# A change to a kernel

A Trainium2 kernel in raw Bass. Each change is traced through the code before it is run; then its result is given, and at the end why.

## The inputs

From the reference program:

~~~python
D_MODEL = 1024
BATCH = 1
SEQ = 256
DEPTH = 2
DEC_BATCH = 8
DEC_SEQ = 8
PAST_LEN = 2048
PAGE_SIZE = 128
D_A = D_MODEL // 2
H_A = 4
HD_A = D_A // H_A
CHUNK = 128
D_B = D_MODEL // 2
H_B = 8
BH_B = D_B // H_B
CONV_W = 4
LRU_C = 8.0
D_C = D_MODEL // 2
HG_C = 16
G_C = D_C // HG_C
P_STATE = 64
N_BRANCH = 3
D_BR = D_MODEL // 2
IN_COLS = 2 * D_A + 2 * D_B + D_C + N_BRANCH * D_MODEL
D_FF = 11 * D_MODEL // 4
N_EXPERTS = 8
TOP_K = 2
D_EXP = D_FF // 2
N_DENSE = (DEPTH + 1) // 2
N_MOE = DEPTH // 2
EPS = 1e-6
kernel_name = 'hybrid_gmlp_rglru_s5_decoder_step'
F32 = jnp.float32
~~~

The reference program's inputs, by name, type and shape:

~~~text
x_prompt: float32 [1, 256, 1024]
x_sample: float32 [8, 8, 1024]
state_conv_b: float32 [2, 8, 3, 512]
state_lru_b: float32 [2, 8, 512]
state_s5_re: float32 [2, 8, 32, 64]
state_s5_im: float32 [2, 8, 32, 64]
norm_mix_g: float32 [2, 1024]
w_in: float32 [2, 1024, 5632]
b_gate: float32 [2, 3072]
a_ln_g: float32 [2, 512]
a_ln_b: float32 [2, 512]
a_ws: float32 [2, 4, 128, 128]
a_bs: float32 [2, 4, 128]
b_conv_w: float32 [2, 4, 512]
b_conv_b: float32 [2, 512]
b_wa: float32 [2, 8, 64, 64]
b_ba: float32 [2, 512]
b_wx: float32 [2, 8, 64, 64]
b_bx: float32 [2, 512]
b_lam: float32 [2, 512]
c_lam_re: float32 [2, 32, 64]
c_lam_im: float32 [2, 32, 64]
c_log_dt: float32 [2, 32]
c_b_re: float32 [2, 32, 64, 16]
c_b_im: float32 [2, 32, 64, 16]
c_c_re: float32 [2, 32, 16, 64]
c_c_im: float32 [2, 32, 16, 64]
c_d: float32 [2, 512]
c_glu_w: float32 [2, 512, 512]
c_glu_b: float32 [2, 512]
w_branch: float32 [2, 3, 512, 1024]
w_out: float32 [2, 1024, 1024]
norm_ffn_g: float32 [2, 1024]
ffn_w_gate: float32 [1, 1024, 2816]
ffn_w_up: float32 [1, 1024, 2816]
ffn_w_down: float32 [1, 2816, 1024]
moe_router_w: float32 [1, 1024, 8]
moe_router_b: float32 [1, 8]
moe_w_gate: float32 [1, 8, 1024, 1408]
moe_w_up: float32 [1, 8, 1024, 1408]
moe_w_down: float32 [1, 8, 1408, 1024]
final_norm_g: float32 [1024]
~~~

## The kernel

This version passes the check below. Parts that the changes do not touch are left out, as marked.

~~~python
from contextlib import ExitStack
import concourse.bass as bass
from concourse import mybir
ALU = mybir.AluOpType
ACT = mybir.ActivationFunctionType
F32 = mybir.dt.float32
F32R = mybir.dt.float32r
AX_X = mybir.AxisListType.X
P = 128
D, DEPTH, SEQ, NSEQ, TS = 1024, 2, 256, 8, 8
T = SEQ + NSEQ * TS
KD = D // P
# ... lines 13 to 18 left out
NST = 16
SLOT_N = 24
HG = 16
LC, NCH = TS, T // TS
NP = SEQ // LC
ST_TRANS, ST_K, ST_U, ST_INJECT, ST_T, ST_Y, ST_Z, ST_GLU = 1, 3, 5, 7, 9, 12, 17, 20
NEXP = 8
FT = 11
# ... lines 27 to 34 left out
UNIT_G, UNIT_A, UNIT_V = 2 * FT + KD, FT, FT + KD
SLOTS = 128
# ... lines 37 to 68 left out
class Ring:
    def __init__(self, banks):
        self.banks, self.n, self.drained, self.of = banks, 0, {}, {}
    def take(self, key):
        b = self.n % self.banks
        self.of[key] = (b, self.n, self.drained.get(b, 0))
# ... lines 75 to 77 left out
        self.of[key] = self.n
# ... lines 79 to 83 left out
        self.chunks, self.order = {}, []
        self.loads = {"split": [], "whole": []}
        self.split, self.reader = {}, {}
# ... lines 87 to 110 left out
        self.split[key] = self.n_split
# ... lines 112 to 176 left out
def build(nc, x_in, small_in, final_in, router_in, rb_in, pl_in, rows_in, w_in, w_br, w_glu, w_wo, w_gu, w_dn, w_moe,
# ... lines 178 to 180 left out
    with ExitStack() as ctx:
        at = [-(-nc.sbuf_base // 32) * 32]
        def sb(name, shape, dt=F32, where=None):
            size = 4
            for w in shape[1:]:
                size *= w
            t = nc.alloc_sbuf_tensor_at(name, shape, dt, offset=at[0] if where is None else where)
            if where is None:
                at[0] += -(-size // 32) * 32
            return t
        def sem(name):
            return ctx.enter_context(nc.semaphore(name))
# ... lines 193 to 206 left out
        eye = sb("eye", [P, HG])
        restart = sb("restart", [P, NP])
        eps = sb("eps", [P, 1])
        steps = sb("steps", [P, NP + LC + 1])
# ... lines 211 to 213 left out
        sp_at = at[0]
        sp = sb("sp", [P, 22, DEPTH * NST])
        zr_at = at[0]
        zr = sb("zr", [P, 2, NST // 2, NP])
        kp = sb("kp", [P, KB, LC, HG], where=at[0] - 2048)
# ... lines 219 to 223 left out
        powers_at = at[0]
        E = sb("E", [P, 2, DEPTH * NST, NP])
        up = sb("up", [P, 2, DEPTH * NST, LC + 1])
        powers_end = at[0]
        pl_at = at[0]
# ... lines 229 to 234 stand in the diff
        w_at = at[0]
        w_hi = [sb(f"w_hi{i}", [P, CHUNK], F32R) for i in range(SPLIT)]
        w_lo = [sb(f"w_lo{i}", [P, CHUNK], F32R) for i in range(SPLIT)]
        th_at = at[0]
# ... lines 239 to 244 left out
        s5_last_at = at[0]
# ... lines 246 to 248 left out
        e_at = at[0]
        toep = sb("toep", [P, 2 * NST, P])
        b_t = sb("b_t", [P, 2, NST, P], where=e_at)
        xbuf = sb("xbuf", [P, KB, XB])
        at[0] = e_at + 22528
        mix_at = at[0]
        mix = sb("mix", [P, 7936])
        bbar = sb("bbar", [P, 2, NST, 2 * HG], where=whole_at)
        bcomp = [sb(f"bcomp{c}", [P, NST, HG], where=whole_at + 4096 + 1024 * c) for c in range(2)]
        ln_rows = sb("ln_rows", [P, 2, DB], where=mix_at + 4 * 3840)
        uc = sb("uc", [P, KB, LC, NCH], where=mix_at)
        zy = sb("zy", [P, KB, 8 * NCH], where=mix_at)
        squares = [sb("squares0", [P, KD, T], where=mix_at), sb("squares1", [P, KD, T], where=mix_at + 4 * 12 * T)]
        y_fin = sb("y_fin", [P, KD, T], where=mix_at + 4 * 2560)
        acc_at = at[0]
        acc = sb("acc", [P, KD, T])
        bpow = sb("bpow", [P, 2, NST // 2, LC * HG], where=acc_at)
        cpow = sb("cpow", [P, 2, NST, (LC + 1) * HG])
        sx = sb("sx", [P, 2, NST, NCH])
        cross = sb("cross", [P, NST // 2, (LC + 1) * HG], where=at[0] - 5120)
        assert at[0] - acc_at == 33792
        def part(name, tile, k=KB):
            return sb(name, [P, k, T], F32R, where=mix_at + 4 * T * tile)
        ya_hi, ya_lo = part("ya_hi", 4), part("ya_lo", 8)
        yb_hi, yb_lo = sb("yb_hi", [P, KB, T], F32R, where=mix_at + 4 * 6656), part("yb_lo", 12)
        yc_hi, yc_lo = part("yc_hi", 0), part("yc_lo", 16)
        glu_t = sb("glu_t", [P, KB, T], where=mix_at + 4 * 4 * T)
        yc = sb("yc", [P, KB, T], where=mix_at + 4 * 8 * T)
        acc_hi, acc_lo = part("acc_hi", 4, KD), sb("acc_lo", [P, KD, T], F32R, where=acc_at)
        def over(name, shape, dt, where):
            size = 4 * shape[1] * (shape[2] if len(shape) > 2 else 1)
            return sb(name, shape, dt, where), where + -(-size // 32) * 32
        uraw, cur = [], e_at
        for i in range(URAW - 1):
            t, cur = over(f"uraw{i}", [P, UCHUNK], F32, cur)
            uraw.append(t)
# ... lines 285 to 290 stand in the diff
        cur, uw_hi, uw_lo = acc_at, [], []
        for i in range(SPLIT):
# ... lines 293 to 296 left out
        assert cur <= at[0] <= nc.sbuf_usable_end, (cur, at[0], nc.sbuf_usable_end)
        cur, mraw, mw_hi, mw_lo = e_at, [None] * MRAW, [None] * MSPLIT, [None] * MSPLIT
        mraw[0], cur = over("mraw0", [P, MCHUNK], F32, cur)
        sq_fin = sb("sq_fin", [P, KD, T], where=e_at)
        mraw[1], cur = over("mraw1", [P, MCHUNK], F32, cur)
        assert cur <= mix_at
        x_hi, cur = sb("x_hi", [P, KD, 2, SLOTS], F32R, powers_at), powers_at + 16 * KD // 2 * SLOTS
        scat, cur = over("scat", [P, T], F32R, cur)
        assert cur <= powers_end
# ... lines 306 to 310 left out
        assert cur <= acc_at
# ... lines 312 to 314 left out
        assert cur <= at[0]
# ... lines 316 to 318 left out
        assert cur <= hn_at + 8 * KD * T
# ... lines 320 to 325 left out
        before, cur = over("before", [P, P], F32, cur)
# ... lines 327 to 335 left out
        assert cur <= th_at
        x_lo = [sb(f"x_lo{q}", [P, 2, 2, SLOTS], F32R, where)
                for q, where in enumerate((cur, cur + 16 * SLOTS, sp_at, zr_at))]
        assert cur + 32 * SLOTS <= s5_last_at
# ... lines 340 to 345 stand in the diff
        a_bank, v_bank, y_bank = bank[0:3], bank[3:5], bank[7]
        y_banks = (bank[7], bank[5], bank[6], bank[7])
# ... lines 348 to 353 left out
        accf = acc[:, :, :].rearrange("p k t -> p (k t)")
        lru_a, lru_d = tiles(accf, 0), tiles(accf, KB * T)
        n_ph = DEPTH * NST * (NP + LC + 1)
        phase, turns_n = (cpow[:, c, :, :].rearrange("p s n -> p (s n)")[:, 512:512 + n_ph].rearrange("p (n j) -> p n j", j=NP + LC + 1)
                          for c in range(2))
        mag = sx[:, 0, :, :].rearrange("p s n -> p (s n)")[:, 0:DEPTH * NST * (LC + 1)].rearrange("p (n j) -> p n j", j=LC + 1)
        def sm(name, l, i=0, n=1, t=None):
            return (small if t is None else t)[:, l, SM[name] + i:SM[name] + i + n]
        def mat(name, n, **kw):
            return pl[:, PL[name]:PL[name] + n]
        def cst(row, l, i=0, n=NST):
            return sp[:, row, l * NST + i:l * NST + i + n]
        (R_DT, R_X, R_TH, R_M, R_Y, R_R, R_N, R_SH, R_SN, R_C1, R_CS, R_AR, R_AI, R_NR, R_CR, R_CI, R_T, R_T2,
# ... lines 367 to 376 left out
        layer_loaded, ln_loaded = sem("layer_loaded"), sem("ln_loaded")
        const_ready = sem("const_ready")
        layer_prepared = sem("layer_prepared")
        power_ready, bpow_ready, cpow_ready = sem("power_ready"), sem("bpow_ready"), sem("cpow_ready")
        turned_full, turned_free = sem("turned_full"), sem("turned_free")
# ... lines 382 to 388 left out
        act_done = sem("act_done")
        pool_done = sem("pool_done")
# ... lines 391 to 396 stand in the diff
        x_ready = sem("x_ready")
# ... lines 398 to 400 left out
        bbar_ready = sem("bbar_ready")
# ... lines 402 to 473 left out
        def rounds(engine, round_, ahead=None, again=None):
            most = round_(0)
            if most is None:
# ... lines 477 to 483 left out
                    again()
# ... lines 485 to 490 stand in the diff
                    slot, _, freed = plan.chunks[key]
# ... lines 492 to 510 left out
                if l == 0:
                    s0 = plan.split[("unit", l)]
                    with sync.Fori(0, N_UNITS) as u:
                        for g in range(UNIT_G):
                            sync.wait_ge(lo_ready, s0 + g + 1 - URAW + UNIT_G * u)
# ... lines 516 to 520 left out
            def item(p, e, u, it, last):
                for c in range(N_CHUNK):
                    sync.wait_ge(lo_ready, parted(it, c - MRAW))
                    if c in (2, 3):
                        sync.wait_ge(v_full, V.of[("wo", 1, KD - 1)][1] + 1)
# ... lines 526 to 536 left out
        def _(pool):
            n = [0]
            def chain(ins):
                n[0] += 1
                ins.then_inc(pool_done, 1)
                pool.wait_ge(pool_done, n[0])
            def load_layer(l):
                pool.dma_start(pl[:, :], pl_in[l]).then_inc(layer_loaded, 16)
                pool.dma_start(bs_row[:, :], rows_in[l, 2:3].to_broadcast([P, DB])).then_inc(layer_loaded, 16)
            def load_ln(l):
                for r in range(2):
                    pool.dma_start(ln_rows[:, r, :], rows_in[l, r:r + 1].to_broadcast([P, DB])).then_inc(ln_loaded, 16)
# ... lines 549 to 565 left out
            chain(pool.tensor_copy(steps[:, NP:NP + LC + 1], steps[:, 0:LC + 1]))
            pool.tensor_scalar(steps[:, 0:NP], steps[:, 0:NP], float(LC), None, ALU.mult).then_inc(steps_ready, 1)
# ... lines 568 to 572 left out
            pool.dma_start(rb[:, :], rb_in.to_broadcast([P, NEXP])).then_inc(small_loaded, 16)
            gap = (LC - 1) * HG
            none = cpow[:, 0, :, :].rearrange("p s n -> p (s n)")[:, 0:KB * gap].rearrange("p (k n) -> p k n", k=KB)
# ... lines 576 to 578 left out
            pool.memset(bbar[:, :, :, :], 0.0).then_inc(bbar_clear, 1)
# ... lines 580 to 583 left out
            while w < LC:
                top = mag[:, :, w:w + 1].to_broadcast([P, DEPTH * NST, w])
                chain(pool.tensor_tensor(mag[:, :, w + 1:2 * w + 1], mag[:, :, 1:w + 1], top, ALU.mult))
                w *= 2
            pool.tensor_copy(sp[:, R_R8], mag[:, :, LC]).then_inc(decay_powers, 1)
            for l in range(DEPTH):
# ... lines 590 to 595 stand in the diff
                    chain(pool.tensor_tensor(c[:, :, 0], c[:, :, 0], c[:, :, 1], ALU.add))
                    pool.tensor_scalar(c[:, :, 1], c[:, :, 0], -1.0, None, ALU.mult).then_inc(c_ready, 1)
                ws = mat("ws", 512).rearrange("p (h t) -> p h t", h=H_A)
                pool.affine_select(out=ws, in_=ws, compare_op=ALU.is_ge, fill=0.0, base=0,
                                   pattern=[[0, H_A], [1, P]], channel_multiplier=-1).then_inc(layer_prepared, 1)
                wss = mat("ws_s", 256).rearrange("p (h t) -> p h t", h=H_A)
# ... lines 602 to 610 stand in the diff
                chain(pool.tensor_tensor(ah0[:, 0], h0r, ar, ALU.mult))
                chain(pool.tensor_tensor(ah_t[:, :, :], h0i, ai, ALU.mult))
                chain(pool.tensor_tensor(ah0[:, 0], ah0[:, 0], ah_t[:, :, :], ALU.subtract))
# ... lines 614 to 627 stand in the diff
                                  u_dram[l, :, :, :, t].rearrange("g h k c -> h k g c")).then_inc(u_loaded, 16)
                pool.wait_ge(v_ready, l + 1)
                pool.dma_start(va_out[l], v_tok[64:128, 2, :]).then_inc(va_stored, 16)
                pool.wait_ge(a_free, A.of[("xb", l, KB - 1)][1] + 1)
# ... lines 632 to 639 left out
                pool.sem_inc(ends_read, 1)
                pool.wait_ge(k_written, 16 * (l + 1))
                pool.wait_ge(states_full, 2 * (l + 1))
                for t in range(LC):
                    p0, n0 = HG * (LC - 1 - t), HG * (LC - 1 - t)
                    pool.dma_start(toep[p0:p0 + HG].rearrange("p (k g) n -> p k g n", k=KB),
                                  k_dram[l, :, :, :, n0:n0 + P].rearrange("g h k n -> h k g n")).then_inc(toep_loaded, 16)
# ... lines 647 to 652 left out
                for g in range(8):
                    pool.dma_start(zc[HG * g:HG * g + HG].rearrange("p k (t c) -> p k t c", t=LC),
# ... lines 655 to 665 left out
        def _(act):
            n = [0]
            def chain(ins):
                n[0] += 1
                ins.then_inc(act_done, 1)
                act.wait_ge(act_done, n[0])
# ... lines 672 to 675 left out
            def split(l, upto):
                while todo and plan.split[todo[0]] <= first[l] + upto and todo[0][1] == l:
                    key = todo.pop(0)
                    g = plan.split[key]
                    slot, loads, _ = plan.chunks[key]
                    act.wait_ge(landed[slot], loads)
                    reader = plan.reader.get(g - SPLIT)
                    if reader:
                        act.wait_ge(count_of[reader[0]], reader[1])
                    act.activation(w_hi[g % SPLIT][:, :], raw[slot][:, :], ACT.Copy).then_inc(hi_ready, 1)
# ... lines 686 to 690 left out
            def unit_high(u, g):
# ... lines 692 to 694 left out
                act.wait_ge(ulanded[g % URAW], uloads(g) + 16 * (UNIT_G // URAW) * u)
                act.wait_ge(*u_reader(0, g - SPLIT, u))
                act.activation(unit_ring(u, g)[0][:, 0:w], uraw[g % URAW][:, 0:w], ACT.Copy).then_inc(hi_ready, 1)
            def norm(key, r, between=None):
                for k in range(KD if r < 2 * DEPTH else 0):
                    if r:
                        act.wait_ge(x_ready, 8 * (r - 1) + k + 1)
# ... lines 702 to 707 stand in the diff
                act.activation(warm[:, r // 2:r // 2 + 1], eps[:, :], ACT.Sqrt)
                if r:
                    act.wait_ge(hn_ready, 8 * r)
                act.activation(rs[:, :], evac(key, P, T), ACT.Sqrt, bias=eps[:, :], scale=1.0 / D).then_inc(a_free, 1)
                if between:
                    between()
# ... lines 714 to 717 left out
            def phases(m):
                if m == 1:
                    act.wait_ge(phase_ready, 1)
                    act.activation(E[:, 1], phase[:, :, 0:NP], ACT.Sin, scale=-6.283185)
                    chain(act.activation(up[:, 1], phase[:, :, NP:], ACT.Sin, scale=-6.283185))
                if m == 2:
                    chain(act.activation(phase, phase, ACT.Sin, scale=-3.1415925))
                if m == 3:
                    chain(act.activation(phase, phase, ACT.Square))
                    act.activation(up[:, 0], phase[:, :, NP:], ACT.Copy, scale=-2.0, bias=1.0).then_inc(phase_act, 1)
                    act.activation(E[:, 0], phase[:, :, 0:NP], ACT.Copy, scale=-2.0, bias=1.0).then_inc(phase_act, 1)
            todo = [k for k in plan.chunks if k in plan.split]
# ... lines 730 to 735 left out
            act.wait_ge(consts_in, 1)
            act.activation(sp[:, R_E, 0:8], sp[:, R_L, 0:8], ACT.Exp, scale=-1.0).then_inc(consts_act, 1)
            for l in range(DEPTH):
                if l == 0:
                    split(l, 2)
                norm(("norm1", l), 2 * l)
                if l == 0:
                    act.wait_ge(consts_in, 2)
                    act.activation(sp[:, R_SH], sp[:, R_N], ACT.Sin, scale=0.5).then_inc(consts_act, 1)
                    act.activation(sp[:, R_SN], sp[:, R_N], ACT.Sin).then_inc(consts_act, 1)
# ... lines 746 to 749 left out
                for m in range(KB):
# ... lines 751 to 753 left out
                    act.activation(uc[:, m], evac(("uc", l, m), P, T).rearrange("p (c s) -> p s c", s=LC), ACT.Copy)\
                        .then_inc(a_free, 1)
                act.wait_ge(a_free, A.of[("uc", l, KB - 1)][1] + 1)
# ... lines 757 to 763 left out
                def turn(h):
                    for i in range(4 * h, 4 * h + 4):
                        act.wait_ge(turned_full, 8 * l + i + 1)
# ... lines 767 to 769 left out
                def tap(m):
                    if m == 0:
                        act.wait_ge(pads_ready, l + 1)
                    act.wait_ge(a_free, A.of[("xb", l, m)][1] + 1)
# ... lines 774 to 792 left out
                def gate(k, m):
# ... lines 794 to 796 left out
                    if q >= 2:
                        prev = (l * 3 + k) * 8 + m - 2
                        pk = ("branch", prev // 24, prev // 8 % 3, prev % 8)
                        act.wait_ge(v_free, V.of[pk][1] + 1)
# ... lines 801 to 805 left out
                for s in range(SLOT_N):
# ... lines 807 to 812 left out
                    if s == 3:
# ... lines 814 to 818 left out
                        act.wait_ge(a_free, A.of[("ri", l, 7)][1] + 1)
# ... lines 820 to 988 left out
        def _(dve):
            n = [0]
            def chain(ins):
                n[0] += 1
                ins.then_inc(dve_done, 1)
                dve.wait_ge(dve_done, n[0])
            todo = [k for k in plan.chunks if k in plan.split]
            todo.sort(key=plan.split.get)
            def split(l, upto):
                while todo and plan.split[todo[0]] <= first[l] + upto and todo[0][1] == l:
                    key = todo.pop(0)
                    g = plan.split[key]
                    slot = plan.chunks[key][0]
                    dve.wait_ge(hi_ready, g + 1)
                    dve.tensor_tensor(w_lo[g % SPLIT][:, :], raw[slot][:, :], w_hi[g % SPLIT][:, :].bitcast(F32),
                                      ALU.subtract).then_inc(lo_ready, 1)
            def low(it, c):
                dve.wait_ge(hi_ready, parted(it, c))
                dve.tensor_tensor(mw_lo[c % MSPLIT][:, :], mraw[c % MRAW][:, :], mw_hi[c % MSPLIT][:, :].bitcast(F32),
                                  ALU.subtract).then_inc(lo_ready, 1)
            def unit_low(u, g):
# ... lines 1010 to 1012 left out
                dve.wait_ge(hi_ready, plan.split[("unit", 0)] + g + 1 + UNIT_G * u)
                dve.tensor_tensor(unit_ring(u, g)[1][:, 0:w], uraw[g % URAW][:, 0:w],
                                  unit_ring(u, g)[0][:, 0:w].bitcast(F32), ALU.subtract).then_inc(lo_ready, 1)
            def norm(key, r, gain, between=None):
# ... lines 1017 to 1019 left out
                def low(k):
                    dve.wait_ge(xn_ready, 8 * r + k + 1)
                    dve.wait_ge(hnh_ready, 8 * r + k + 1)
                    dve.tensor_tensor(hn_lo[:, k], squares[r % 2][:, k], hn_hi[:, k].bitcast(F32), ALU.subtract).then_inc(hn_ready, 1)
# ... lines 1024 to 1035 left out
            def bc(ap, shape):
                return ap.unsqueeze(len(shape) - 1).to_broadcast(shape)
            row = lambda r: sp[:, r]
            dve.wait_ge(const_ready, 4)
            dve.tensor_reduce(eye[:, :], ident[:, :].rearrange("p (b h) -> p h b", h=HG), AX_X, ALU.add).then_inc(eye_ready, 1)
# ... lines 1041 to 1078 left out
            def more_constants():
# ... lines 1080 to 1097 left out
                chain(dve.tensor_tensor(row(R_CI), row(R_CI), row(R_T2), ALU.subtract))
                chain(dve.tensor_tensor(row(R_CI), row(R_CI), row(R_T), ALU.mult))
                split(0, 3)
            def phase_turns():
# ... lines 1102 to 1104 left out
                full = [P, DEPTH * NST, NP + LC + 1]
                chain(dve.tensor_tensor(phase, f.unsqueeze(2).to_broadcast(full), steps[:, :].unsqueeze(1).to_broadcast(full), ALU.mult))
                chain(dve.tensor_scalar(turns_n, phase, 12582912.0, None, ALU.add))
                dve.scalar_tensor_tensor(phase, turns_n, -12582912.0, phase, ALU.add, ALU.subtract).then_inc(phase_ready, 1)
            def step_powers():
                dve.wait_ge(decay_powers, 1)
                dve.wait_ge(phase_act, 1)
                chain(dve.tensor_tensor(up[:, 0], up[:, 0], mag, ALU.mult))
                dve.tensor_tensor(up[:, 1], up[:, 1], mag, ALU.mult).then_inc(power_ready, 1)
                dve.wait_ge(power_ready, 1)
            def router_low():
# ... lines 1116 to 1118 left out
                chain(dve.tensor_tensor(router_lo, router[:, :, :], router_hi.bitcast(F32), ALU.subtract))
            for l in range(DEPTH):
# ... lines 1121 to 1123 left out
                        dve.wait_ge(t, 16)
                norm(("norm1", l), 2 * l, lambda k: sm("g_mix", l, k))
# ... lines 1126 to 1147 stand in the diff
                if l == 0:
# ... lines 1149 to 1168 stand in the diff
                        dve.wait_ge(turned_full, 8 * l + 4)
# ... lines 1170 to 1180 stand in the diff
                input_powers(0, (6, 7))
                seg = xbuf[:, :, 3 + SEQ:].rearrange("p k (b s) -> p k b s", s=SEG)
                cv = mat("conv", 96).rearrange("p (k b w) -> p k b w", k=KB, w=3)
# ... lines 1184 to 1188 left out
                dve.sem_inc(pads_ready, 1)
                split(l, 8)
                dve.wait_ge(a_free, A.of[("va", l, 1, 2)][1] + 1)
# ... lines 1192 to 1204 left out
                for b, w in enumerate((P, P, P)):
                    vt = v_tok[0:w, b]
                    chain(dve.tensor_scalar(vt, vt, mv[0:w, b, 0:1], lnr[0:w, b:b + 1], ALU.subtract, ALU.mult))
# ... lines 1208 to 1214 left out
                def k_diag():
# ... lines 1216 to 1223 left out
                    dve.sem_inc(k_ready, 1)
                def states(i):
                    half_ = NST // 2
                    s0, n0 = half_ * i, l * NST + half_ * i
# ... lines 1228 to 1231 left out
                    full = [P, half_, NP]
# ... lines 1233 to 1269 left out
                    dve.sem_inc(states_ready, 1)
                def conv():
# ... lines 1272 to 1283 left out
                    dve.sem_inc(xc_ready, 1)
                def mixed():
                    for h in range(H_A):
# ... lines 1287 to 1293 left out
                        dve.tensor_tensor(tmp[:, SEQ:T].rearrange("p (b t) -> p b t", t=TS),
                                          src[:, SEQ:T].rearrange("p (b t) -> p b t", t=TS),
                                          bs[:, 0:TS].unsqueeze(1).to_broadcast([P, NSEQ, TS]), ALU.add).then_inc(v_free, 1)
                        dve.wait_ge(v_free, q + 1)
                        dve.wait_ge(a_free, A.of[("ua", l, h)][1] + 1)
                        chain(dve.tensor_tensor(ug[:, h], tmp[:, :], ug[:, h], ALU.mult))
                    dve.sem_inc(ya_ready, 1)
# ... lines 1301 to 1316 left out
                def branch(k, m):
# ... lines 1318 to 1321 left out
                    dve.wait_ge(a_free, A.of[("gate", l, k, m)][1] + 1)
# ... lines 1323 to 1330 left out
                def y_low(y, hi, lo, n):
                    dve.wait_ge(y_hi_ready, 6 * l + n)
                    dve.tensor_tensor(lo, y, hi.bitcast(F32), ALU.subtract).then_inc(y_lo_ready, 1)
                def acc_low(m):
                    dve.wait_ge(acc_hi_ready, KD * l + m + 1)
                    dve.tensor_tensor(acc_lo[:, m], acc[:, m], acc_hi[:, m].bitcast(F32), ALU.subtract).then_inc(acc_lo_ready, 1)
                def glu():
                    dve.wait_ge(z_loaded, 128 * (l + 1))
                    dve.wait_ge(a_free, A.of[("glu", l, 3)][1] + 1)
# ... lines 1340 to 1343 left out
                for s in range(SLOT_N):
# ... lines 1345 to 1347 left out
                    if s == 8:
                        dve.wait_ge(lru_ready, l + 1)
                        dve.wait_ge(a_free, A.of[("gb", l, 3)][1] + 1)
# ... lines 1351 to 1373 left out
                    if s == 0:
                        dve.wait_ge(a_free, A.of[("xb", l, 3)][1] + 1)
# ... lines 1376 to 1385 left out
                def scaled_low(k):
                    dve.wait_ge(hnh_ready, 16 * l + 8 + k + 1)
                    dve.scalar_tensor_tensor(hn_lo[:, k], x[:, k], sm("g_ffn", l, k), hn_hi[:, k].bitcast(F32), ALU.mult,
                                             ALU.subtract).then_inc(hn_ready, 1)
# ... lines 1390 to 1393 left out
                for m in range(KD):
# ... lines 1395 to 1399 left out
                    dve.sem_inc(x_ready, 1)
# ... lines 1401 to 1405 left out
                if l == 0:
# ... lines 1407 to 1409 left out
                    dve.sem_inc(sum_ready, 1)
                    dve.sem_inc(xn_ready, KD)
# ... lines 1412 to 1414 left out
                if l == 1:
                    scaled_low(KD - 1)
                    summed(KD - 1)
                    dve.sem_inc(sum_ready, 1)
                    dve.sem_inc(xn_ready, KD)
# ... lines 1420 to 1423 left out
                    dve.wait_ge(a_free, A.of[("logits",)][1] + 1)
                    full = [P, 3, NEXP]
# ... lines 1426 to 1442 left out
                    dve.tensor_tensor(df, m2, m1, ALU.subtract).then_inc(diff_ready, 1)
# ... lines 1444 to 1448 left out
                    chain(dve.tensor_tensor(k1, k1, bc(p1, full), ALU.mult))
                    chain(dve.tensor_tensor(k2, k2, bc(p2, full), ALU.mult))
# ... lines 1451 to 1460 left out
                    full = [P, 3, 2, SLOTS]
                    dve.tensor_tensor(disp[:, :, :, :], slot_no[:, :].unsqueeze(1).unsqueeze(1).to_broadcast(full),
                                      rt[:, 5, :, 0:2].unsqueeze(3).to_broadcast(full), ALU.is_equal).then_inc(disp_ready, 1)
                    dve.wait_ge(comb_hi_ready, 1)
                    chain(dve.tensor_tensor(comb_lo[:, :, :], comb[:, :, :], comb_hi[:, :, :].bitcast(F32), ALU.subtract))
                    low(0, 1)
# ... lines 1467 to 1472 stand in the diff
                    def hid_low(f):
                        dve.wait_ge(hid_hi_ready, hb + f + 1 + FT * u)
                        dve.wait_ge(v_free, vb + f + 1 + UNIT_V * u)
                        dve.tensor_tensor(hid_lo[:, f], silu[:, f % 3], hid_hi[:, f].bitcast(F32), ALU.subtract)\
                            .then_inc(hid_lo_ready, 1)
# ... lines 1478 to 1483 stand in the diff
                            dve.tensor_tensor(th[:, f % 2], a_bank[f % 3][:, 0:T], rs[:, :], ALU.mult).then_inc(a_free, 1)
# ... lines 1485 to 1517 left out
            def dispatch(key):
                full = [P, 3, 2, SLOTS]
                dve.tensor_tensor(disp[:, :, :, :], slot_no[:, :].unsqueeze(1).unsqueeze(1).to_broadcast(full),
                                  key.unsqueeze(3).to_broadcast(full), ALU.is_equal).then_inc(disp_ready, 1)
            def round_(r):
# ... lines 1523 to 1531 left out
                def item(p, e, u, it, last):
# ... lines 1533 to 1548 left out
                    def result_low(q):
                        dve.wait_ge(ym_hi_ready, q + 1 + 4 * it)
                        c = slice(QTR * q, QTR * q + QTR)
                        dve.scalar_tensor_tensor(ym_lo[:, c], wide_bank[q][:, 0:QTR], slot_w[:, 0:1],
                                                 ym_hi[:, c].bitcast(F32), ALU.mult, ALU.subtract).then_inc(v_free, 1)
# ... lines 1554 to 1618 left out
            def again():
                dve.sem_inc(again_x, 1)
# ... lines 1621 to 1627 left out
        def _(pe):
# ... lines 1629 to 1646 left out
            def product(out, w, rhs, full):
                for k, (a, b) in enumerate(zip(w, rhs)):
                    mm = pe.matmul(out, a, b, start=(k == 0), stop=(k == len(w) - 1))
                mm.then_inc(full, 1)
            def product3(out, w_h, w_l, x_h, x_l, full=None, start=True, stop=True, ready=None, after=None):
                n = len(w_h)
                for k in range(n):
# ... lines 1654 to 1658 left out
                    if full is not None and k == n - 1:
                        mm.then_inc(full, 1)
# ... lines 1661 to 1690 left out
            for l in range(DEPTH):
# ... lines 1692 to 1694 left out
                for j in range(2):
                    for i in range(2):
                        w_h, w_l = (w[:, :].rearrange("p (k n) -> p k n", k=4) for w in parts(("va", l, j, i)))
                        for b, t0 in enumerate(TOKS):
                            if i == 0:
                                a_take(("va", l, j, b))
                            out = a_bank[A.of[("va", l, j, b)][0]][:, 0:256]
                            product3(out, [hn_hi[:, 4 * i + k, t0:t0 + P] for k in range(4)],
                                     [hn_lo[:, 4 * i + k, t0:t0 + P] for k in range(4)],
# ... lines 1704 to 1710 stand in the diff
                        elif l:
                            pe.wait_ge(z_ready, KB * l)
                        for j in range(4):
                            mm = pe.transpose(s5_bank[:, i % 2, P * j:P * j + P], bpow[:, i % 4 // 2, 4 * (i % 2) + j], ident[:, :])
                        mm.then_inc(turned_full, 1)
                turn(0)
# ... lines 1717 to 1725 stand in the diff
                            mm = pe.matmul(y_bank[j:j + 32, P * k:P * k + P], bbar[:, c, s], cpow[:, c, s, 0:P],
                                           start=c == 0, stop=c == 1)
                    mm.then_inc(k_full, 1)
                def inject(i):
# ... lines 1730 to 1734 left out
                    half_ = NST // 2
                    for s in range(half_):
                        for c in range(2):
                            for g in range(2):
                                mm = pe.matmul(s5_bank[64 * g:64 * g + 64, c, NCH * s:NCH * s + NCH],
                                               b_t[:, c, half_ * i + s, 64 * g:64 * g + 64], drive[:, 2 * (half_ * i + s) + g],
# ... lines 1741 to 1809 left out
                if l == 1:
# ... lines 1811 to 1819 left out
                    def logits():
                        pe.wait_ge(a_free, A.of[("logits_t",)][1] + 1)
# ... lines 1822 to 1855 left out
                for u in range(N_UNITS):
                    for g in range(UNIT_G):
# ... lines 1858 to 1861 left out
                        pe.wait_ge(lo_ready, s0 + g + 1 + UNIT_G * u)
# ... lines 1863 to 1896 left out
            def round_(r):
                pe.wait_ge(disp_ready, 1 + N_PAIRS * r)
                if isinstance(r, int):
                    pe.wait_ge(a_free, A.of[("tok", 11)][1] + 1)
# ... lines 1901 to 1904 left out
                pe.sem_inc(round_begun, 1)
# ... lines 1906 to 1983 left out
def kernel(x_prompt, x_sample, state_conv_b, state_lru_b, state_s5_re, state_s5_im, norm_mix_g, w_in, b_gate,
# ... lines 1985 to 2034 left out
    def chunks(w, width):
# ... lines 2036 to 2042 left out
    br = host(w_branch)
# ... lines 2044 to 2080 left out
~~~

## The check

Each version is built for the chip and then run in the instruction-level simulator with its race detector on. The run must end, and the outputs must be finite and agree with the reference within bounds. A version can fail by a data race, a semaphore race, a deadlock, NaN or inf, wrong values, a read of memory that it has not written, or a refusal by the build. The simulator fills memory that was never written with NaN and refuses most reads of bytes that still belong to an earlier tile.

## Change 1, to the kernel above

~~~diff
--- before.py
+++ after.py
@@ -229,6 +229,7 @@
         pl = sb("pl", [P, NPL])
         drive = sb("drive", [P, 2 * NST, NCH], where=pl_at)
         bs_row = sb("bs_row", [P, DB])
+        raw_at = at[0]
         raw = [sb(f"raw{i}", [P, CHUNK]) for i in range(RAW)]
         whole_at = at[0]
         raw += [sb(f"raw{RAW + i}", [P, CHUNK]) for i in range(WHOLE)]
@@ -285,6 +286,13 @@
         assert cur <= mix_at
         uraw.append(sb(f"uraw{URAW - 1}", [P, UCHUNK], where=whole_at))
         silu = sb("silu", [P, 3, T], where=w_at)
+        next_at = w_at + 4 * 3 * T
+        next_bcomp = [sb(f"next_bcomp{c}", [P, NST, HG], where=next_at + 1024 * c) for c in range(2)]
+        next_pow = [sb(f"next_pow{i}", [P, 2, NST // 2, (LC + 1) * HG], where=next_at + 2048 + 9216 * i) for i in range(2)]
+        assert next_at + 2048 + 2 * 9216 <= th_at
+        next_bbar = sb("next_bbar", [P, 2, NST, 2 * HG], where=raw_at)
+        next_cross = sb("next_cross", [P, NST // 2, (LC + 1) * HG], where=raw_at + 4096)
+        next_t = [sb(f"next_t{i}", [P, NST, HG], where=raw_at + 4096 + 1024 * i) for i in range(4)]
         hid_hi, cur = over("hid_hi", [P, FT, T], F32R, mix_at)
         hid_lo, cur = over("hid_lo", [P, FT, T], F32R, cur)
         assert cur <= acc_at
@@ -340,6 +348,9 @@
         bank = [ctx.enter_context(nc.psum_tensor(f"bank{i}", [P, 512], F32)) for i in range(5)]
         s5_bank = ctx.enter_context(nc.psum_tensor("s5_bank", [P, 2, 512], F32))
         bank += [s5_bank[:, 0], s5_bank[:, 1], ctx.enter_context(nc.psum_tensor("bank7", [P, 512], F32))]
+        bbar_dram = nc.dram_tensor("bbar_scratch", [P, 2, NST, 2 * HG], F32).ap()
+        bpow_dram = nc.dram_tensor("bpow_scratch", [2, P, 2, NST // 2, LC * HG], F32).ap()
+        cpow_dram = nc.dram_tensor("cpow_scratch", [2, P, 2, NST // 2, (LC + 1) * HG], F32).ap()
         u_dram = nc.dram_tensor("u_scratch", [DEPTH, 8, HG, KB, LC, NCH], F32).ap()
         k_dram = nc.dram_tensor("k_scratch", [DEPTH, 8, HG, KB, (2 * LC - 1) * HG], F32).ap()
         z_dram = nc.dram_tensor("z_scratch", [DEPTH, 2, LC, HG, KB, 4, NCH], F32).ap()
@@ -391,6 +402,10 @@
         consts_in = sem("consts_in")
         consts_act = sem("consts_act")
         decays_done = sem("decays_done")
+        next_ready, next_done = sem("next_ready"), sem("next_done")
+        bbar_stored, cpow_stored = sem("bbar_stored"), sem("cpow_stored")
+        bpow_stored = [sem(f"bpow_stored{h}") for h in range(2)]
+        bpow_loaded, cpow_loaded, bbar_loaded = sem("bpow_loaded"), sem("cpow_loaded"), sem("bbar_loaded")
         steps_ready, phase_ready, phase_act = sem("steps_ready"), sem("phase_ready"), sem("phase_act")
         decay_powers, c_ready, ah0_ready, bbar_clear = (sem(v) for v in ("decay_powers", "c_ready", "ah0_ready", "bbar_clear"))
         consts_done = sem("consts_done")
@@ -485,6 +500,9 @@
         @block.sync
         def _(sync):
             for l in range(DEPTH):
+                if l:
+                    sync.wait_ge(next_done, 1)
+                    sync.wait_ge(bbar_stored, 16)
                 for key in plan.order:
                     if key[1] != l:
                         continue
@@ -590,6 +608,7 @@
                 if l:
                     pool.wait_ge(x_ready, 16 * (l - 1) + 8)
                     load_layer(l)
+                    pool.memset(next_bbar[:, :, :, :], 0.0).then_inc(bbar_clear, 1)
                 pool.wait_ge(layer_loaded, 32 * (l + 1))
                 for k in ("c_re", "c_im"):
                     c = mat(k, 512).rearrange("p (s g h) -> p s g h", g=2, h=HG)
@@ -602,9 +621,24 @@
                 pool.affine_select(out=wss, in_=wss, compare_op=ALU.is_ge, fill=0.0, base=64,
                                    pattern=[[0, H_A], [1, 64]], channel_multiplier=-1).then_inc(layer_prepared, 1)
                 if l:
+                    pool.wait_ge(next_ready, 1)
+                    pool.dma_start(bbar_dram, next_bbar[:, :, :, :]).then_inc(bbar_stored, 16)
+                    for h in range(2):
+                        pool.wait_ge(next_ready, 2 + h)
+                        pool.dma_start(bpow_dram[h], next_pow[h][:, :, :, 0:LC * HG]).then_inc(bpow_stored[h], 16)
+                    for h in range(2):
+                        pool.wait_ge(next_ready, 4 + h)
+                        pool.dma_start(cpow_dram[h], next_pow[h][:, :, :, :]).then_inc(cpow_stored, 16)
                     pool.wait_ge(x_ready, 16 * l)
-                    pool.memset(bbar[:, :, :, :], 0.0).then_inc(bbar_clear, 1)
+                    pool.wait_ge(bbar_stored, 16)
+                    for h in range(2):
+                        pool.wait_ge(bpow_stored[h], 16)
+                    pool.wait_ge(cpow_stored, 32)
+                    pool.dma_start(bpow[:, :, :, :], bpow_dram[0]).then_inc(bpow_loaded, 16)
                     load_ln(l)
+                    for h in range(2):
+                        pool.dma_start(cpow[:, :, NST // 2 * h:NST // 2 * h + NST // 2], cpow_dram[h]).then_inc(cpow_loaded, 16)
+                    pool.dma_start(bbar[:, :, :, :], bbar_dram).then_inc(bbar_loaded, 16)
                 pool.wait_ge(power_ready, 1)
                 h0r, h0i = (mat(k, 128).rearrange("p (s b) -> p s b", b=NSEQ) for k in ("h0_re", "h0_im"))
                 ar, ai = (up[:, c, l * NST:l * NST + NST, LC:LC + 1].to_broadcast([P, NST, NSEQ]) for c in range(2))
@@ -614,14 +648,18 @@
                 chain(pool.tensor_tensor(ah0[:, 1], h0r, ai, ALU.mult))
                 chain(pool.tensor_tensor(ah_t[:, :, :], h0i, ar, ALU.mult))
                 pool.tensor_tensor(ah0[:, 1], ah0[:, 1], ah_t[:, :, :], ALU.add).then_inc(ah0_ready, 1)
+                if l:
+                    pool.wait_ge(turned_full, 8 * l + 4)
+                    pool.dma_start(bpow[:, :, :, :], bpow_dram[1]).then_inc(bpow_loaded, 16)
                 pool.wait_ge(k_ready, l + 1)
                 if l == 0:
                     pool.wait_ge(k_cleared, 16 * DEPTH)
                 pool.dma_start(k_dram[l, :, :, :, (LC - 1) * HG:].rearrange("g h k n -> (g h) k n"),
                               kp[:, :, :, :].rearrange("p k j h -> p k (j h)")).then_inc(k_written, 16)
                 pool.wait_ge(u_written, 16 * (l + 1))
-                pool.wait_ge(cpow_ready, 2 * (l + 1))
-                pool.wait_ge(bbar_ready, 4 * (l + 1))
+                if l == 0:
+                    pool.wait_ge(cpow_ready, 2)
+                    pool.wait_ge(bbar_ready, 4)
                 for t in range(LC):
                     p0 = HG * (LC - 1 - t)
                     pool.dma_start(drive[p0:p0 + HG].rearrange("p (k g) c -> p k g c", k=KB),
@@ -702,6 +740,10 @@
                     elif k % 4 == 0:
                         act.wait_ge(x_loaded[k // 4], 16)
                     act.activation(squared(r)[:, k], x[:, k], ACT.Square).then_inc(sq_ready, 1)
+                    if r == 2 and k == 5:
+                        for h in range(2):
+                            act.wait_ge(bpow_stored[h], 16)
+                        act.wait_ge(cpow_stored, 32)
                     if r and k > 4:
                         split(r // 2, k - 5)
                 act.wait_ge(const_ready, 2)
@@ -1126,22 +1168,43 @@
                 if l == 0:
                     phase_turns()
                     more_constants()
-                dve.wait_ge(layer_loaded, 32 * (l + 1))
-                br, bi = (mat(k, 256).rearrange("p (s h) -> p s h", h=HG) for k in ("b_re", "b_im"))
-                cr, ci = (bc(cst(r, l), [P, NST, HG]) for r in (R_CR, R_CI))
-                t = [accf[:, 256 * i:256 * i + 256].rearrange("p (s h) -> p s h", h=HG) for i in range(4)]
-                chain(dve.tensor_tensor(t[0], br, cr, ALU.mult))
-                chain(dve.tensor_tensor(t[1], bi, ci, ALU.mult))
-                chain(dve.tensor_tensor(t[2], br, ci, ALU.mult))
-                chain(dve.tensor_tensor(t[3], bi, cr, ALU.mult))
-                for c, op in ((0, ALU.subtract), (1, ALU.add)):
-                    chain(dve.tensor_tensor(bcomp[c][:, :, :], t[2 * c], t[2 * c + 1], op))
-                dve.wait_ge(bbar_clear, l + 1)
-                for c in range(2):
-                    for g in range(2):
-                        rng = slice(64 * g, 64 * g + 64)
-                        dve.tensor_copy(bbar[rng, c, :, HG * g:HG * g + HG], bcomp[c][rng]).then_inc(bbar_ready, 1)
-                dve.wait_ge(bbar_ready, 4 * (l + 1))
+                def inputs(out, t, to):
+                    br, bi = (mat(k, 256).rearrange("p (s h) -> p s h", h=HG) for k in ("b_re", "b_im"))
+                    lay = l + 1 if to is next_bbar else l
+                    cr, ci = (bc(cst(r, lay), [P, NST, HG]) for r in (R_CR, R_CI))
+                    chain(dve.tensor_tensor(t[0], br, cr, ALU.mult))
+                    chain(dve.tensor_tensor(t[1], bi, ci, ALU.mult))
+                    chain(dve.tensor_tensor(t[2], br, ci, ALU.mult))
+                    chain(dve.tensor_tensor(t[3], bi, cr, ALU.mult))
+                    for c, op in ((0, ALU.subtract), (1, ALU.add)):
+                        chain(dve.tensor_tensor(out[c][:, :, :], t[2 * c], t[2 * c + 1], op))
+                    dve.wait_ge(bbar_clear, lay + 1)
+                    for c in range(2):
+                        for g in range(2):
+                            rng = slice(64 * g, 64 * g + 64)
+                            dve.tensor_copy(to[rng, c, :, HG * g:HG * g + HG], out[c][rng]).then_inc(bbar_ready, 1)
+                    dve.wait_ge(bbar_ready, 4 * (lay + 1))
+                def power_step(i, out, of, n0, j, t):
+                    full = [P, NST // 2, j, HG]
+                    pr, pi = (up[:, c, n0:n0 + NST // 2, 0:j].unsqueeze(3).to_broadcast(full) for c in range(2))
+                    re, im, re_i, im_i = (v.unsqueeze(2).to_broadcast(full) for v in of)
+                    o_r, o_i = (v[:, :, 0:j * HG].rearrange("p s (j h) -> p s j h", h=HG) for v in out)
+                    t = t[:, :, 0:j * HG].rearrange("p s (j h) -> p s j h", h=HG)
+                    if i == 0:
+                        chain(dve.tensor_tensor(o_r, re, pr, ALU.mult))
+                    if i == 1:
+                        chain(dve.tensor_tensor(t, im, pi, ALU.mult))
+                    if i == 2:
+                        chain(dve.tensor_tensor(o_r, o_r, t, ALU.subtract))
+                    if i == 3:
+                        chain(dve.tensor_tensor(o_i, re_i, pi, ALU.mult))
+                    if i == 4:
+                        chain(dve.tensor_tensor(t, im_i, pr, ALU.mult))
+                    if i == 5:
+                        chain(dve.tensor_tensor(o_i, o_i, t, ALU.add))
+                if l == 0:
+                    dve.wait_ge(layer_loaded, 32)
+                    inputs(bcomp, [accf[:, 256 * i:256 * i + 256].rearrange("p (s h) -> p s h", h=HG) for i in range(4)], bbar)
                 split(l, 4)
                 h0r, h0i = (mat(k, 128).rearrange("p (s b) -> p s b", b=NSEQ) for k in ("h0_re", "h0_im"))
                 split(l, 5)
@@ -1149,20 +1212,14 @@
                     step_powers()
                 cs = [mat(k, 512).rearrange("p (s g h) -> p s g h", g=2, h=HG) for k in ("c_re", "c_im")]
                 def powered(out, of, n0, j, between):
-                    full = [P, NST // 2, j, HG]
-                    pr, pi = (up[:, c, n0:n0 + NST // 2, 0:j].unsqueeze(3).to_broadcast(full) for c in range(2))
-                    re, im, re_i, im_i = (t.unsqueeze(2).to_broadcast(full) for t in of)
-                    o_r, o_i = (t.rearrange("p s (j h) -> p s j h", h=HG) for t in out)
-                    t = cross[:, :, 0:j * HG].rearrange("p s (j h) -> p s j h", h=HG)
-                    chain(dve.tensor_tensor(o_r, re, pr, ALU.mult))
-                    chain(dve.tensor_tensor(t, im, pi, ALU.mult))
-                    between(0)
-                    chain(dve.tensor_tensor(o_r, o_r, t, ALU.subtract))
-                    chain(dve.tensor_tensor(o_i, re_i, pi, ALU.mult))
-                    between(1)
-                    chain(dve.tensor_tensor(t, im_i, pr, ALU.mult))
-                    chain(dve.tensor_tensor(o_i, o_i, t, ALU.add))
+                    for i in range(6):
+                        power_step(i, out, of, n0, j, cross)
+                        if i in (1, 3):
+                            between(i // 2)
                 def input_powers(h, chunks):
+                    if l:
+                        split(l, chunks[1])
+                        return
                     half_ = slice(NST // 2 * h, NST // 2 * h + NST // 2)
                     b_ = [bcomp[c][:, half_] for c in range(2)]
                     if h:
@@ -1170,11 +1227,14 @@
                     powered([bpow[:, c] for c in range(2)], b_ + b_, l * NST + NST // 2 * h, LC, lambda i: split(l, chunks[i]))
                     dve.sem_inc(bpow_ready, 1)
                 def output_powers(h, chunks):
+                    if l:
+                        split(l, chunks[1])
+                        return
                     half_ = slice(NST // 2 * h, NST // 2 * h + NST // 2)
                     if l == 0 and h == 0:
                         dve.wait_ge(k_cleared, 16 * DEPTH)
                         dve.wait_ge(phase_act, 2)
-                    dve.wait_ge(c_ready, 2 * (l + 1))
+                    dve.wait_ge(c_ready, 2)
                     powered([cpow[:, c, half_] for c in range(2)], [c[:, half_, i] for i in range(2) for c in cs],
                             l * NST + NST // 2 * h, LC + 1, lambda i: split(l, chunks[i]))
                     dve.sem_inc(cpow_ready, 1)
@@ -1467,6 +1527,31 @@
                     continue
                 ab, vb, s0 = A.of[("unit", l)], V.of[("unit", l)], plan.split[("unit", l)]
                 hb = 0
+                def next_constants(k):
+                    if k == -1:
+                        dve.wait_ge(layer_loaded, 64)
+                        inputs(next_bcomp, [t[:, :, :] for t in next_t], next_bbar)
+                        dve.sem_inc(next_ready, 1)
+                    if 0 <= k < 12:
+                        h = k // 6
+                        half_ = slice(NST // 2 * h, NST // 2 * h + NST // 2)
+                        b_ = [next_bcomp[c][:, half_] for c in range(2)]
+                        power_step(k % 6, [next_pow[h][:, c] for c in range(2)], b_ + b_, (l + 1) * NST + half_.start, LC, next_cross)
+                        if k % 6 == 5:
+                            dve.sem_inc(next_ready, 1)
+                    if 12 <= k < 24:
+                        h = k // 6 - 2
+                        half_ = slice(NST // 2 * h, NST // 2 * h + NST // 2)
+                        if k == 12:
+                            dve.wait_ge(c_ready, 4)
+                        if k % 6 == 0:
+                            dve.wait_ge(bpow_stored[h], 16)
+                        power_step(k % 6, [next_pow[h][:, c] for c in range(2)], [c[:, half_, i] for i in range(2) for c in cs],
+                                   (l + 1) * NST + half_.start, LC + 1, next_cross)
+                        if k % 6 == 5:
+                            dve.sem_inc(next_ready, 1)
+                        if k == 23:
+                            dve.sem_inc(next_done, 1)
                 for u in range(N_UNITS):
                     def usplit(g):
                         unit_low(u + g // UNIT_G, g % UNIT_G)
@@ -1478,6 +1563,8 @@
                     for g in range(UNIT_G):
                         if g or u:
                             usplit(g + 2)
+                        if g % 2:
+                            next_constants((u * UNIT_G + g) // 2 - 2)
                         if g < 2 * FT and g % 2 == 0:
                             f = g // 2
                             dve.wait_ge(a_full, ab + f + 1 + UNIT_A * u)
@@ -1704,7 +1791,10 @@
                                      [w_h[:, k] for k in range(4)], [w_l[:, k] for k in range(4)],
                                      a_full if i else half_read if b == 2 else None, start=i == 0, stop=i == 1)
                 def turn(h):
-                    pe.wait_ge(bpow_ready, 2 * l + h + 1)
+                    if l:
+                        pe.wait_ge(bpow_loaded, 16 * (h + 1))
+                    else:
+                        pe.wait_ge(bpow_ready, h + 1)
                     for i in range(4 * h, 4 * h + 4):
                         if i >= 2:
                             pe.wait_ge(turned_free, 8 * l + i - 1)
@@ -1717,9 +1807,12 @@
                 for m in range(KB):
                     project(("xb", l, m))
                 def k_of():
-                    pe.wait_ge(cpow_ready, 2 * (l + 1))
                     if l:
+                        pe.wait_ge(cpow_loaded, 32)
+                        pe.wait_ge(bbar_loaded, 16)
                         pe.wait_ge(z_ready, KB * l)
+                    else:
+                        pe.wait_ge(cpow_ready, 2)
                     for s in range(NST):
                         j, k = 32 * (s % 4), s // 4
                         for c in range(2):
~~~

### Trace

1. The diff, in order:
- New overlays: `next_bcomp` and `next_pow` at `next_at = w_at + 4 * 3 * T`; `next_bbar`, `next_cross`, `next_t` from `raw_at`.
- New DRAM scratch: `bbar_dram`, `bpow_dram`, `cpow_dram`.
- New semaphores: `next_ready`, `next_done`, and the stored and loaded ones.
- Sync: two waits before layer 1's loads.
- Pool: clears `next_bbar`, stores the precomputed tables, reloads them; `cpow_ready`/`bbar_ready` waits become layer 0 only.
- ACT: three waits in `norm` at `r == 2 and k == 5`.
- DVE: `inputs` and `power_step` factored out; layer 1's powers return early; `next_constants` runs inside layer 0's units.
- PE: `turn` and `k_of` wait on the DMA counts in layer 1.

2. Sizes. T = 256 + 64 = 320, so silu takes 3840 bytes. `next_bcomp` is 2 × 1024. `next_pow` is 2·8·144·4 = 9216 each. The end is w_at + 3840 + 2048 + 18432 = 24320. The `va` view takes four groups of 256 columns, so CHUNK is 1024 and a chunk is 4096 bytes; three hi/lo pairs make 24576. The printed assert bounds this end by `th_at`. `next_cross` ends at raw_at + 4096 + 4608 = 8704, which needs three raw chunks. RAW is left out and no assert covers it; that stays open.

3. Does `next_constants` visit every k once? UNIT_G = 22 + 8 = 30, and D_FF = 2816 is 22 tiles, so two units of 11. Odd g gives index 1 → -2, 3 → -1, 5 → 0. Unit 1 at g = 1 is index 31 → k = 13. Index 51 gives k = 23, and index 59 gives 27, idle. UNIT_G is even, so parity survives the unit change. All of -1..23 run once.

4. `next_ready` values: k = -1 gives 1, k = 5 gives 2, k = 11 gives 3, k = 17 gives 4, k = 23 gives 5. Pool waits 1, then `2 + h` = 2, 3, then `4 + h` = 4, 5. Each `sem_inc` follows a `chain` or the wait `bbar_ready >= 4 * (lay + 1)`, so the write has completed before the count. `next_done` likewise follows a chain.

5. Which layer do the helpers see? They are called with l = 0. `lay = l + 1 if to is next_bbar else l` gives 1, so `cst(r, 1)`, `bbar_clear >= 2` (initial memset plus `next_bbar`), and `bbar_ready >= 8` (4 + 4). `(l + 1) * NST` selects layer 1 of `up`. `c_ready >= 4` is two increments for each of two layers. All reachable.

6. Can DVE and Pool block each other? At k = -1 DVE waits `layer_loaded >= 64`. Pool issues that load after `x_ready >= 8`, which DVE gave before the units. Pool then does the c and mask work and waits next_ready = 1. At k = 12 DVE waits `bpow_stored[0]`, whose store needs only next_ready 2; k = 18 waits `bpow_stored[1]`, needing 3. No cycle in the printed lines.

7. Overwriting `next_pow[0]` at k = 12: the DMA may still be reading it. `dve.wait_ge(bpow_stored[h], 16)` demands the full count on a per-half semaphore. The Trainium skill's DMA page says only the full 16 means every engine landed and that shared semaphores can mislead, so two semaphores are right here. `cpow_stored` carries two DMAs but is only waited at 32.

8. Are the overlaid bytes idle? The memset of `next_bbar` follows `x_ready >= 8`; those residual additions follow the wo products, which follow layer 0's splits, so raw readers are finished. `next_bcomp` and `next_pow` lie in w_hi/w_lo, whose last PE readers are unit 0's products at g = 0 and g = 1; DVE waits for both on its own stream before k = -1 at g = 3. `next_t` and `next_cross` overlap, but every write of `out` from `next_t` is chained before k = 1 writes `next_cross`.

9. Is the space handed back safely? Sync waits `next_done` and `bbar_stored` before layer 1's raw loads, covering `next_cross` and `next_bbar`. ACT's first layer 1 split is at r = 2, k = 5, and the new waits stand just above that `split`. They need x_ready 14 at most, while the stores need no later x. DVE's `w_lo` writes wait for `hi_ready` behind ACT.

10. Reload targets. `bpow` (8192 bytes at acc_at) and `cpow` lie over the unit weight copies; `bbar` lies at `whole_at`, over the last `uraw`. All loads follow `pool.wait_ge(x_ready, 16 * l)` = 16, the last unit additions, so the unit readers are done. Scratch reads follow the full stored counts. Coverage: bbar is cleared then filled, bpow 8·16 columns, cpow 9·16 columns, so nothing unwritten is loaded.

11. The second bpow half overwrites the first. Pool waits `turned_full >= 8 * l + 4` = 12; PE's four groups of `turn(0)` each increment on their last transpose. PE then waits bpow_loaded 32. The second DMA starts only after PE has passed 16, so the count of 16 cannot be mixed. PE's `turn(0)` does not depend on Pool's later instructions. `k_of` waits cpow_loaded 32 and bbar_loaded 16.

12. Removed waits. DVE's layer_loaded 64 for layer 1 is met earlier at k = -1, so `conv` and `bs_row` are covered. Did Pool's dropped `cpow_ready`/`bbar_ready` protect `drive`, which overlays pl? DVE's b and c reads ended before next_ready 5, already waited by Pool; the h0 columns lie past the end of `drive`. PE's dropped `bpow_ready` also ordered s5_bank; the printed `z_ready >= KB * l` remains, and bpow_loaded itself follows x_ready 16.

13. Do stale totals remain? In layer 1 bpow_ready and cpow_ready stop at 2, and bbar_ready reaches 8. Every printed waiter is now layer 0 only or counts 8. A waiter in left-out lines cannot be judged.

14. Legality: DVE operands keep three free dims as before, copies use equal partition ranges, Pool touches only SBUF and DRAM, and the DMAs name matching shapes. The early return calls `split(l, chunks[1])`, which includes the earlier chunk, so no split is lost.

15. Weighing: no certain fault was found. The riskiest access is ACT's layer 1 `w_hi` write over `next_pow` while its store runs; `act.wait_ge(cpow_stored, 32)` closes it. What remains is the unseen RAW and waits in left-out lines. A pass is the forecast.

Verdict before the run: it passes the check (chance of passing: 79 in 100).

### Result

The version passed the check. It also gave the right result on a Trainium2 chip.

## Why change 1 passed

A near version failed with a semaphore race:

~~~text
SemaphoreRace: DVE (I-5057) waits for semaphore $155 next_stored >= 32, which can be met by Pool (I-1492) (incremented it to 16), Pool (I-1494) (incremented it to 32) and also by Pool (I-1494) (incremented it to 32), Pool (I-1496) (incremented it to 48): on hardware the wait may pass after either.
~~~

From that version to this one (the hunks that bear on the fault; 3 others are left out):

~~~diff
--- before.py
+++ after.py
@@ -403,5 +403,7 @@
         consts_act = sem("consts_act")
         decays_done = sem("decays_done")
-        next_ready, next_stored, next_done = sem("next_ready"), sem("next_stored"), sem("next_done")
+        next_ready, next_done = sem("next_ready"), sem("next_done")
+        bbar_stored, cpow_stored = sem("bbar_stored"), sem("cpow_stored")
+        bpow_stored = [sem(f"bpow_stored{h}") for h in range(2)]
         bpow_loaded, cpow_loaded, bbar_loaded = sem("bpow_loaded"), sem("cpow_loaded"), sem("bbar_loaded")
         steps_ready, phase_ready, phase_act = sem("steps_ready"), sem("phase_ready"), sem("phase_act")
@@ -501,5 +503,5 @@
                 if l:
                     sync.wait_ge(next_done, 1)
-                    sync.wait_ge(next_stored, 16)
+                    sync.wait_ge(bbar_stored, 16)
                 for key in plan.order:
                     if key[1] != l:
@@ -621,13 +623,16 @@
                 if l:
                     pool.wait_ge(next_ready, 1)
-                    pool.dma_start(bbar_dram, next_bbar[:, :, :, :]).then_inc(next_stored, 16)
+                    pool.dma_start(bbar_dram, next_bbar[:, :, :, :]).then_inc(bbar_stored, 16)
                     for h in range(2):
                         pool.wait_ge(next_ready, 2 + h)
-                        pool.dma_start(bpow_dram[h], next_pow[h][:, :, :, 0:LC * HG]).then_inc(next_stored, 16)
+                        pool.dma_start(bpow_dram[h], next_pow[h][:, :, :, 0:LC * HG]).then_inc(bpow_stored[h], 16)
                     for h in range(2):
                         pool.wait_ge(next_ready, 4 + h)
-                        pool.dma_start(cpow_dram[h], next_pow[h][:, :, :, :]).then_inc(next_stored, 16)
+                        pool.dma_start(cpow_dram[h], next_pow[h][:, :, :, :]).then_inc(cpow_stored, 16)
                     pool.wait_ge(x_ready, 16 * l)
-                    pool.wait_ge(next_stored, 80)
+                    pool.wait_ge(bbar_stored, 16)
+                    for h in range(2):
+                        pool.wait_ge(bpow_stored[h], 16)
+                    pool.wait_ge(cpow_stored, 32)
                     pool.dma_start(bpow[:, :, :, :], bpow_dram[0]).then_inc(bpow_loaded, 16)
                     load_ln(l)
@@ -736,4 +741,8 @@
                         act.wait_ge(x_loaded[k // 4], 16)
                     act.activation(squared(r)[:, k], x[:, k], ACT.Square).then_inc(sq_ready, 1)
+                    if r == 2 and k == 5:
+                        for h in range(2):
+                            act.wait_ge(bpow_stored[h], 16)
+                        act.wait_ge(cpow_stored, 32)
                     if r and k > 4:
                         split(r // 2, k - 5)
@@ -1533,16 +1540,16 @@
                         if k % 6 == 5:
                             dve.sem_inc(next_ready, 1)
-                    if 18 <= k < 30:
-                        h = k // 6 - 3
+                    if 12 <= k < 24:
+                        h = k // 6 - 2
                         half_ = slice(NST // 2 * h, NST // 2 * h + NST // 2)
-                        if k == 18:
+                        if k == 12:
                             dve.wait_ge(c_ready, 4)
                         if k % 6 == 0:
-                            dve.wait_ge(next_stored, 16 * (2 + h))
+                            dve.wait_ge(bpow_stored[h], 16)
                         power_step(k % 6, [next_pow[h][:, c] for c in range(2)], [c[:, half_, i] for i in range(2) for c in cs],
                                    (l + 1) * NST + half_.start, LC + 1, next_cross)
                         if k % 6 == 5:
                             dve.sem_inc(next_ready, 1)
-                        if k == 29:
+                        if k == 23:
                             dve.sem_inc(next_done, 1)
                 for u in range(N_UNITS):
~~~

The easiest place to break is the reuse of `next_pow[h]`. Pool's store to `bpow_dram[h]` reads it, and DVE then overwrites it with the output powers. `dve.wait_ge(bpow_stored[h], 16)` keeps the two apart: each semaphore receives one DMA's increment, so 16 can only mean that this store is complete.

The near version counted all five stores on `next_stored`, and DVE waited for `16 * (2 + h)`, 32 for h = 0. Pool does not wait between the bbar store and the two bpow stores for the earlier ones to finish. The message says 32 can be met by I-1492 and I-1494, or by I-1494 and I-1496. These are likely the stores of bbar, half 0 and half 1, in issue order.

The rule is in the message, and the Trainium skill's DMA page supports it: a later DMA's engine increments can fill the count before an earlier DMA has landed, so each in-flight slot that is waited for separately needs its own semaphore. The near `sync.wait_ge(next_stored, 16)` had the same weakness (not run as a separate failure); `bbar_stored` removes it.

`cpow_stored` still collects two DMAs, but Pool and ACT wait only for the full 32. `bpow_loaded` is waited at 16 and 32, yet its second DMA is issued after `turned_full` reaches 12, when PE has already passed 16.

The trace in hindsight. Step 7 decided it: it gave the DMA counting rule and tied it to `bpow_stored[h]`, the line whose near form failed. Step 11 applied the same test to `bpow_loaded`. Recounted and right: indices 3 and 51 give k = -1 and 23, x_ready is 14 at r = 2, k = 5, and the second reload waits for 8 + 4 = 12.

Step 2's "three hi/lo pairs" rests on `SPLIT`, which is not printed; the printed assert carries the bound instead. The size of `RAW` and the waits in left-out lines (steps 2 and 13) stayed open. The pass shows that they caused no failure in this check. The separate chip result covers only the run made there.

To carry over. When several DMAs in flight increment one semaphore, check every wait below their total: give each buffer that is reused early its own semaphore, or show that the next DMA is issued only after the earlier wait has passed or after the DMAs that it counts have completed.
